# A change to a kernel

A Trainium2 kernel in raw Bass. Each change is traced through the code before it is run; then its result is given, and at the end why.

## The inputs

From the reference program:

~~~python
D_MODEL = 2048
BATCH = 1
SEQ = 128
DEPTH = 1
DEC_BATCH = 1
DEC_SEQ = 128
PAST_LEN = 128
GRID_W = 64
NORM_EPS = 1e-6
M_HEADS = 4
M_QK = 128
M_V = 256
M_CHUNK = 64
M_QK_W = M_HEADS * M_QK
M_V_W = M_HEADS * M_V
M_GATES = 4 * M_HEADS
A_HEADS = 16
A_KV = 4
A_GROUP = A_HEADS // A_KV
A_HD = 64
A_Q_W = A_HEADS * A_HD
A_KV_W = A_KV * A_HD
WINDOW = 128
ROPE_THETA = 10000.0
D_FF = 5632
N_MOD = 9
IN_SIZES = (M_QK_W, M_QK_W, M_V_W, M_V_W, M_GATES, A_Q_W, A_KV_W, A_KV_W, D_MODEL, D_MODEL)
IN_COLS = 2 * M_QK_W + 2 * M_V_W + M_GATES + A_Q_W + 2 * A_KV_W + 2 * D_MODEL
kernel_name = 'hybrid_mlstm_swa_flow_step'
~~~

The reference program's inputs, by name, type and shape:

~~~text
x_prompt: float32 [1, 128, 2048]
x_sample: float32 [1, 128, 2048]
cache_attn_k: float32 [1, 1, 128, 4, 64]
cache_attn_v: float32 [1, 1, 128, 4, 64]
state_mlstm_C: float32 [1, 1, 2, 4, 256, 128]
state_mlstm_n: float32 [1, 1, 2, 4, 128]
state_mlstm_m: float32 [1, 1, 2, 4]
c: float32 [1, 2048]
c_ctx: float32 [2048]
ada_w: float32 [1, 2048, 18432]
ada_b: float32 [1, 18432]
norm_ffn1_w: float32 [1, 2048]
ffn1_wi: float32 [1, 2048, 11264]
ffn1_wo: float32 [1, 5632, 2048]
norm_mix_w: float32 [1, 2048]
w_in: float32 [1, 2048, 8720]
mlstm_gate_b: float32 [1, 16]
mlstm_norm_w: float32 [1, 1024]
attn_q_norm_w: float32 [1, 64]
attn_k_norm_w: float32 [1, 64]
attn_sink: float32 [1, 16]
w_proj_m: float32 [1, 1024, 2048]
w_proj_a: float32 [1, 1024, 2048]
w_out: float32 [1, 2048, 2048]
norm_ffn2_w: float32 [1, 2048]
ffn2_wi: float32 [1, 2048, 11264]
ffn2_wo: float32 [1, 5632, 2048]
~~~

## The kernel

This version passes the check below. Parts that the changes do not touch are left out, as marked.

~~~python
from contextlib import ExitStack
import numpy as np
import concourse.bass as bass
from concourse import mybir
F32 = mybir.dt.float32
F32R = mybir.dt.float32r
ALU = mybir.AluOpType
ACT = mybir.ActivationFunctionType
AX = mybir.AxisListType
P = 128
D = 2048
KD = D // P
GROUPS = 2
CTX, LAT = 0, 1
TOK = GROUPS * P
CH = 512
NCH = D // CH
D_FF = 5632
FCH = D_FF // CH
MH, MQK, MV = 4, 128, 256
AH, AKV, HD = 16, 4, 64
NMOD = 9
EPS = 1e-6
GRID_W = 64
NEG = -3.0e38
# ... lines 26 to 34 left out
NG = 4 * MH
IN_GM = ZCH * CH + NG
U_F1 = 0
FFN_UNITS = 16 + (FCH - 1) * 24 + 8
U_IN = U_F1 + FFN_UNITS
# ... lines 40 to 46 left out
RAW, SPL = 4, 4
SH1, SC1, G1, SH2, SC2, G2, SH3, SC3, G3 = range(NMOD)
# ... lines 49 to 59 stand in the diff
    c = np.zeros((P, C_W), np.float32)
    s, t = np.arange(P)[:, None], np.arange(P)[None, :]
    c[:, C_ID:C_ID + P] = s == t
# ... lines 63 to 81 left out
        self.eng, self.sem, self.n = eng, sem, 0
    def __call__(self, *instructions):
        for ins in instructions:
# ... lines 85 to 87 left out
def build(nc, I, O):
    ctx = ExitStack()
    with ctx:
        def sem(name):
            return ctx.enter_context(nc.semaphore(name))
        def sems(name, n):
            return [sem(f"{name}{i}") for i in range(n)]
        BASE = (nc.sbuf_base + 63) // 64 * 64
        top = [BASE]
        def place(name, shape, dt=F32, at=None):
            if at is not None:
                top[0] = at
            size = 4 * int(np.prod(shape[1:]))
            t = nc.alloc_sbuf_tensor_at(name, shape, dt, offset=top[0])
            top[0] += (size + 31) // 32 * 32
            assert top[0] <= 229344, (name, top[0])
            return t
# ... lines 105 to 111 left out
        cst = place("cst", [P, C_W])
        adacols = place("adacols", [P, NMOD * KD, GROUPS])
        ctile = place("ctile", [P, KD, 32])
        normw = place("normw", [P, 3, KD])
        acol = place("acol", [P, KD, GROUPS])
# ... lines 117 to 123 stand in the diff
        acc = place("acc", [P, GROUPS, D])
        AFTER_ACC = top[0]
        ada_x = place("ada_x", [P, 2, 4, CH], at=SLOT)
# ... lines 127 to 132 left out
        Z = place("Z", [P, GROUPS, ZW], at=SLOT)
        SCR = top[0]
        ada_w_sb = place("ada_w_sb", [P, 4, 4, CH])
# ... lines 136 to 141 stand in the diff
        ada_bias = place("ada_bias", [P, 2, CH])
# ... lines 143 to 172 left out
        n0_rows = place("n0_rows", [2 * MH, P])
# ... lines 174 to 179 stand in the diff
        CT = place("CT", [P, 2 * MH, MV + 1], at=SCR + 16480)
        c_new = place("c_new", [P, 2, MH * 2, MQK], at=SCR + 16480)
        qkT = place("qkT", [P, 4, MH, P], at=SCR + 16480 + 8256)
# ... lines 183 to 189 left out
        kTz_lat = place("kTz_lat", [P, AKV, 2, 2 * P], at=SCR + 16480)
        qT = place("qT", [P, GROUPS, AH // 2, P], at=SCR + 16480 + 8256 + 2048)
        probT = place("probT", [P, 2, CH])
# ... lines 193 to 198 stand in the diff
        mix = place("mix", [P, GROUPS, D], at=SLOT + 16384)
        n_new = place("n_new", [2, MH * P], at=SCR + 16480 + 8256)
        ps = nc.alloc_psum_tensor("ps", [P, 8, CH], F32)
        gate_dram = nc.dram_tensor("gate_dram", (3, KD, GROUPS, P), F32).ap()
        ident = cst[:, C_ID:C_ID + P]
        raw_landed = sems("raw_landed", RAW)
        hi_ready, lo_ready, units_done = sem("hi_ready"), sem("lo_ready"), sem("units_done")
        cst_landed, rows_landed, x_landed = sem("cst_landed"), sem("rows_landed"), sem("x_landed")
# ... lines 207 to 213 stand in the diff
        gT_ps, gT_ready, ada_blk_ready, ada_T_done = sem("gT_ps"), sem("gT_ready"), sem("ada_blk_ready"), sem("ada_T_done")
        ctile_zeroed = sem("ctile_zeroed")
        bias_zeroed, xm_act, acol_ready = sem("bias_zeroed"), sem("xm_act"), sem("acol_ready")
# ... lines 217 to 219 left out
        norm_ps, xm_ready, xT_hi_ready, xT_lo_ready = sem("norm_ps"), sem("xm_ready"), sem("xT_hi_ready"), sem("xT_lo_ready")
# ... lines 221 to 259 left out
        def landed(c, q):
            if q > 1:
                return 16 * (c + 1)
            return 16 * (c + 1 - min(3, (c - 1) // 2 if c > 1 else 0)) if isinstance(c, int) else 16 * (c - 2)
# ... lines 264 to 269 left out
            def ada_load(n, tiles=range(4)):
                c = PRE_CHUNKS[n]
                if 0 in tiles:
                    at_least(sp, ada_rows_done, n - 1)
                    src = I["ada_b"][0:1, c * CH:(c + 1) * CH].broadcast_to([GROUPS, CH])
                    sp.dma_start(ada_bias[0:GROUPS, n % 2, :], src).then_inc(bias_landed[n % 2], 16)
                for q in tiles:
                    w = I["ada_w"][0].rearrange("(q k p) n -> q p k n", k=4, p=P)[q]
                    if n in (3, 5, 7) and q < 2:
                        at_least(sp, ada_used, 4 * n + q - 7 if n > 3 else 0)
                        sp.dma_start(ada_x[:, q, :, :], w[:, :, c * CH:(c + 1) * CH]).then_inc(ada_x_landed[q], 16)
                    else:
                        at_least(sp, ada_used, 4 * n + q - (7 if n in (4, 6, 8) and q < 2 else 3))
                        sp.dma_start(ada_w_sb[:, q, :, :], w[:, :, c * CH:(c + 1) * CH]).then_inc(ada_landed[q], 16)
# ... lines 284 to 354 left out
        def _(pool):
# ... lines 356 to 373 left out
            for d in range(2):
                pool.dma_start(m0_row[32 * d + MH:32 * d + 2 * MH, :],
                             I["state_mlstm_m"][0, 0, d].rearrange("(h a) -> h a", a=1)).then_inc(misc_landed, 16)
            def gate_load(r):
                for g in range(GROUPS):
                    row = gate_dram[r].rearrange("(a k) g p -> g a k p", a=1)[g]
                    pool.dma_start(gate_bc[:, g, :].rearrange("q (k p) -> q k p", p=P),
                                   row.broadcast_to([P, KD, P])).then_inc(gate_landed, 16)
            def gate_store(r, at):
                pool.dma_start(gate_dram[r].rearrange("k g p -> (k g) p"), gate_rows[:, at, :]).then_inc(gate_stored, 16)
# ... lines 384 to 386 left out
            pool.wait_ge(ada_used, 4 * (ADA_PRE + 2 * (FCH - 1)))
# ... lines 388 to 394 stand in the diff
            pool.dma_start(O["new_mlstm_m"][0, 0:1, 1, :], mt[0:1, 1, 0:MH]).then_inc(state_stored, 16)
# ... lines 396 to 405 left out
            chain = Chain(pool, pool_chain)
# ... lines 407 to 413 left out
            for h0, h1 in ((0, AH), (AH, HN)):
# ... lines 415 to 422 left out
                ins = pool.tensor_tensor(z, z, head_tmp[:, 0:n, :], ALU.add)
                if h0 == 0:
                    chain(ins)
            ins.then_inc(rope_done, 1)
# ... lines 427 to 430 left out
            pool.dma_start(m_normw[:], all_rows(I["mlstm_norm_w"], MH * MV)).then_inc(mnorm_landed, 16)
            pool.wait_ge(mnorm_landed, 16)
            for c in range(2):
                pool.wait_ge(z_copied, ZCH - 1 + c)
                zo = Z[:, :, ZO + c * CH:ZO + (c + 1) * CH]
                ins = pool.tensor_tensor(zo, zo, m_normw[:, c * CH:(c + 1) * CH].unsqueeze(1).to_broadcast([P, GROUPS, CH]), ALU.mult)
# ... lines 437 to 450 stand in the diff
        def _(pe):
            def ada_q(c, q):
# ... lines 453 to 457 left out
                else:
                    pe.wait_ge(ada_landed[q], landed(c, q))
# ... lines 460 to 463 left out
                mm.then_inc(ada_used, 1)
            def ada_acc(c):
                for q in range(4):
                    ada_q(c, q)
            def vec_direct(c):
                pe.wait_ge(ada_rows_done, c)
                pe.wait_ge(ada_landed[0], landed(c, 0))
# ... lines 471 to 487 stand in the diff
                for b in range(4):
                    mm = pe.matmul(ps[32 * b:32 * b + 32, 7, 0:P], cst[:, C_SEL:C_SEL + 32],
                                   ada_rows_sb[:, b * P:(b + 1) * P], start=True, stop=True)
                mm.then_inc(ada_sel_done, 1)
            def ada_T(c):
                pe.wait_ge(ada_blk_ready, c + 1)
                pe.transpose(ps[:, 7, P:2 * P], ada_rows_sb[:, 0:P], ident).then_inc(ada_T_done, 1)
# ... lines 495 to 532 left out
            def x_chunk(us, ux, banks, between=None, stage=None):
                for k in range(8):
                    if stage is not None:
                        pe.wait_ge(xT_lo_ready, 8 * stage + k + 1)
                        if k == 0:
                            pe.wait_ge(xm_act, 8 * stage + 1)
                    unit(us + k, ux, xT_hi, xT_lo, 2 * k, banks, k == 0, k == 7)
                    if between:
                        between(k)
# ... lines 542 to 546 left out
            def ffn(f, u0, stage):
# ... lines 548 to 671 left out
                if f == 0:
# ... lines 673 to 690 stand in the diff
                    gate_T((G3,))
                    step(FCH - 1)
                def end_between(n):
                    if n == 0:
# ... lines 695 to 702 stand in the diff
            ada_sel(0)
            ada_T(0)
# ... lines 705 to 710 left out
            pe.wait_ge(ada_cols_done, 2)
            norm0(range(7, 8))
# ... lines 713 to 730 stand in the diff
                    mm = pe.matmul(ps[0:2 * NG, 4, 0:TOK], wg[:, k, :, :].rearrange("p a n -> p (a n)"), xT[:, k, :],
                                   start=(k + half == 0), stop=(k == KD - 1 and half == 1))
# ... lines 733 to 748 left out
            def scan_T():
# ... lines 750 to 752 left out
                pe.transpose(ps[:, 4, 40:40 + 2 * MH], n0_rows[:], cst[0:2 * MH, C_ID:C_ID + 2 * MH]).then_inc(mT_ps, 1)
            def m_last():
                pe.wait_ge(m_ready, 1)
                for d in range(2):
                    last = (P - 1, 0)[d]
# ... lines 758 to 760 left out
            for v in range(16):
# ... lines 762 to 785 stand in the diff
                    m_last()
# ... lines 787 to 921 left out
            def mixed_T(j):
# ... lines 923 to 936 left out
                                          Z[:, g, o:o + P], ident)
# ... lines 938 to 944 stand in the diff
                    pe.wait_ge(z_copied, {8: 5, 16: 6, 32: 7}[b])
# ... lines 946 to 1007 left out
            for j in range(8):
# ... lines 1009 to 1011 left out
                if j == 4:
                    pe.wait_ge(gm_used, NCH)
                if j == 6:
                    pe.wait_ge(mix_ready, NCH)
# ... lines 1016 to 1020 left out
            for n in range(NCH):
                if n >= 2:
                    pe.wait_ge(x_updated, NCH + n - 1)
                for k in range(8 if n < NCH - 1 else 4):
# ... lines 1025 to 1030 stand in the diff
                if g == CTX:
# ... lines 1032 to 1035 left out
        def _(act):
            chain = Chain(act, act_chain)
            def split(us, ux):
                if isinstance(ux, int) and us + ux >= U_END:
                    return
                slot = (us // 2) % RAW
                if us % 2 == 0:
                    act.wait_ge(raw_landed[slot], 16 * (us // 2 // RAW + 1) + ux * 2)
                at_least(act, units_done, us + ux - SPL + 1)
                half = us % 2
                act.copy(w_hi[:, us % SPL, :, :], raw_w[:, slot, 2 * half:2 * half + 2, :]).then_inc(hi_ready, 1)
            def ada_load(c, par, tiles=range(4), macs=None):
                src = I["ada_b"][0:1, bass.ds(c * CH, CH)].broadcast_to([GROUPS, CH])
                if 0 in tiles:
                    at_least(act, ada_rows_done, c - 1)
                    act.dma_start(ada_bias[0:GROUPS, par, :], src).then_inc(bias_landed[par], 16)
                for q in tiles:
                    w = I["ada_w"][0].rearrange("(q k p) n -> q p k n", k=4, p=P)[q]
                    if macs is None:
                        at_least(act, ada_used, 4 * c + q - 3)
# ... lines 1056 to 1061 stand in the diff
                if before:
# ... lines 1063 to 1071 left out
            def norm0_quarter(q):
# ... lines 1073 to 1079 left out
                for b in range(2):
                    for g in range(GROUPS):
                        k = 4 * q + 2 + b
                        ins = act.activation(xm[:, k, g * P:(g + 1) * P], xm[:, k, g * P:(g + 1) * P], ACT.Identity,
                                             scale=acol[:, k, g:g + 1], bias=adacols[:, SH1 * KD + k, g:g + 1])
# ... lines 1085 to 1122 left out
            def ffn(f, u0):
# ... lines 1124 to 1130 left out
                def ffn_in(i, us, ux, ada=None, last=False, g3=None):
                    first = isinstance(i, int) and i == 0
                    for k in range(16):
                        if not isinstance(i, int) or k or i:
                            split(us + k + AHEAD, ux)
# ... lines 1136 to 1143 stand in the diff
                            ada_load(ada + 2, 0, (1,), (i - 2) * VEC1 + 8)
# ... lines 1145 to 1149 left out
                def step(i, ux, last=False, g3=None):
                    ffn_in(i, u0 + 16, ux, 2 * i + ADA_PRE - 2 if f == 0 else None, last, g3)
                    for k in range(8):
                        split(u0 + 32 + k + AHEAD, ux)
                        if f == 0:
                            if k == 0:
                                ada_load(2 * i + ADA_PRE, 0, (0,))
                            if k == 3 and not last:
                                ada_load(2 * i + ADA_PRE, 0, (2,), (i - 2) * VEC1 + 16)
                            if k == 6 and not last:
                                ada_load(2 * i + ADA_PRE, 0, (3,))
# ... lines 1161 to 1219 left out
            act.dma_start(cst[:], I["consts"]).then_inc(cst_landed, 16)
            for n, name in enumerate(("c_ctx", "c", "norm_ffn1_w", "norm_mix_w", "norm_ffn2_w")):
# ... lines 1222 to 1227 stand in the diff
            act.wait_ge(ctile_zeroed, 1)
            act.activation(ctile[:, :, 0:GROUPS].rearrange("p k g -> p g k"),
# ... lines 1230 to 1249 left out
            def evict(n):
                c, banks = Z_ORDER[n], (0, 2, 0, 2, 6, 6, 6, 4, 6)[n]
                act.wait_ge(units_done, U_IN + 8 * n + 8)
# ... lines 1253 to 1260 left out
                act.activation(dst, src, ACT.Sigmoid if c in (4, 5) else ACT.Copy).then_inc(z_copied, 1)
# ... lines 1262 to 1269 stand in the diff
                    act.activation(den[:], exp_negm[:], ACT.Ln, bias=1.0).then_inc(softplus_ready, 1)
                if v == 28:
                    act.wait_ge(mt_ready, 1)
                    act.activation(exp_negm[:], mt[:].rearrange("p d c -> p (d c)"), ACT.Exp, scale=-1.0).then_inc(exps_ready, 1)
# ... lines 1274 to 1279 left out
            def decays_of(i):
# ... lines 1281 to 1283 left out
                for hd in range(MH):
                    ins = act.activation(decays[:, i % 2, hd, :], ps[:, 4 + i % 2, hd * P:(hd + 1) * P], ACT.Exp,
                                         bias=apad[:, d, g * MH + hd:g * MH + hd + 1], scale=-1.0)
# ... lines 1287 to 1293 left out
            def exps(i):
# ... lines 1295 to 1297 left out
                for c in range(heads):
                    col = 4 * i + c if i < 4 else AH + 2 * (i - 4) + c
                    ins = act.activation(prob[:, i % 2, c * keys:(c + 1) * keys], ps[:, i % 2, c * keys:(c + 1) * keys],
                                         ACT.Exp, bias=neg_max[:, col:col + 1], accum_out=row_sum[:, col:col + 1])
                ins.then_inc(prob_ready, 1)
# ... lines 1303 to 1305 left out
            def mixed_hi(j):
# ... lines 1307 to 1314 stand in the diff
                        act.copy(qkT[:, n, :, :].rearrange("p h t -> p (h t)"), ps[:, n, :]).then_inc(qkT_copied_act, 1)
# ... lines 1316 to 1364 left out
            def blocks_hi(hi, src_ps, done):
                for j in range(8):
                    act.wait_ge(src_ps, j + 1)
                    act.copy(hi[:, 2 * j:2 * j + 2, :].rearrange("p a t -> p (a t)"), ps[:, j, :]).then_inc(done, 1)
# ... lines 1369 to 1374 stand in the diff
                        act.activation(sgm[:], ps[:, 0:2, :], ACT.Sigmoid).then_inc(sgm_ready, 1)
# ... lines 1376 to 1382 stand in the diff
                split(U_OUT + k + AHEAD, 0)
                if k % 8 == 4 and k > 8:
                    n = k // 8 - 1
                    act.wait_ge(x_updated, NCH + n + 1)
# ... lines 1387 to 1397 left out
        def _(dve):
            chain = Chain(dve, dve_chain)
            def split(us, ux):
                if isinstance(ux, int) and us + ux >= U_END:
                    return
                slot, half = (us // 2) % RAW, us % 2
# ... lines 1404 to 1406 left out
            def ada_rows(c, par, uses):
                dve.wait_ge(ada_used, 4 * c + 4)
                dve.wait_ge(bias_landed[par], uses)
                at_least(dve, ada_T_done, c)
                dve.tensor_tensor(ada_rows_sb[:], ps[:, 6, :], ada_bias[:, par, :], ALU.add).then_inc(ada_rows_done, 1)
# ... lines 1412 to 1415 left out
            def ada_blk(c):
                dve.wait_ge(ada_sel_done, c + 1)
                dve.tensor_copy(ada_rows_sb[:, 0:P], ps[:, 7, 0:P]).then_inc(ada_blk_ready, 1)
            def ada_cols(c):
                dve.wait_ge(ada_T_done, c + 1)
# ... lines 1421 to 1426 stand in the diff
                    acol[:], adacols[:, sc * KD:(sc + 1) * KD, :], 1.0,
                    normw[:, s, :].unsqueeze(2).to_broadcast([P, KD, GROUPS]), ALU.add, ALU.mult).then_inc(acol_ready, 1)
            def variance(s, g, squares):
                dve.wait_ge(sumsq_ready, 2 * NCH * s + squares)
                chain(dve.tensor_reduce(small[:, 8 + g:9 + g], small[:, 4 * g:4 * g + NCH], AX.X, ALU.add))
                dve.tensor_scalar(small[:, 10 + g:11 + g], small[:, 8 + g:9 + g], 1.0 / D, EPS, ALU.mult, ALU.add).then_inc(var_ready, 1)
# ... lines 1433 to 1494 left out
            def ffn(f, u0):
# ... lines 1496 to 1500 left out
                def hT_lo_last():
                    for a in range(2):
                        dve.wait_ge(hT_hi_ready, (FCH + 1) * f + FCH + a)
# ... lines 1504 to 1523 stand in the diff
                        if k or not first:
# ... lines 1525 to 1527 left out
                        if ada is not None:
                            if k == 0:
                                ada_blk(ada - 1)
                            if k == 4:
                                ada_cols(ada - 1)
                                ada_rows(ada, 0, 8 * ada + 16)
                            if k == 8:
# ... lines 1535 to 1541 stand in the diff
                            if not first:
                                dve.wait_ge(hT_ps, FCH * f + i)
                            dve.tensor_tensor(h[:], sg[:], ps[:, 2:4, :], ALU.mult).then_inc(h_done, 1)
                def ffn_out(j, us, ux, ada=None, g3=None):
                    for k in range(8):
                        split(us + k + AHEAD, ux)
                        if ada is not None:
# ... lines 1549 to 1551 left out
                            if k == 6:
                                ada_rows(ada + 1, 1, 8 * ada + 16)
# ... lines 1554 to 1566 stand in the diff
                            banks = 4 if n % 2 == 0 else 2
                            dve.wait_ge(units_done, us + ux + k + 1)
                            dve.wait_ge(acc_done, 45 * f + 4 * j + n + 1)
                            dve.tensor_tensor(acc[:, :, c], acc[:, :, c], ps[:, banks:banks + 2, :], ALU.add).then_inc(acc_done, 1)
                def ffn_end(us):
                    done = 45 * f + 4 * (FCH - 1) + 1
# ... lines 1573 to 1583 left out
                    def third(g):
                        c = cols[2]
                        ins = dve.tensor_tensor(acc[:, g, c], acc[:, g, c], ps[:, 4 + g, :], ALU.add)
# ... lines 1587 to 1674 left out
                if f == 0:
                    with dve.Fori(2, FCH) as i:
# ... lines 1677 to 1683 stand in the diff
                    step(FCH - 1)
                ffn_end(u0 + 16 + 24 * (FCH - 1))
            dve.memset(ada_bias[:], 0.0).then_inc(bias_zeroed, 1)
            dve.memset(ctile[:], 0.0).then_inc(ctile_zeroed, 1)
            dve.wait_ge(ctile_zeroed, 1)
            dve.memset(ctile[:, 0, 16:17], 1.0).then_inc(one_ready, 1)
# ... lines 1690 to 1692 left out
            for t in scan:
                ins = dve.memset(t[:], NEG)
# ... lines 1695 to 1701 stand in the diff
            for g in range(GROUPS):
                variance(0, g, 2 * NCH)
# ... lines 1704 to 1734 left out
            def log_forget():
                dve.wait_ge(softplus_ready, 1)
                den_v = den[:].rearrange("p (d g h) -> p d g h", d=2, g=GROUPS)
                for d in range(2):
                    ins = dve.scalar_tensor_tensor(by_dgh(lf[:])[:, d], f_pre[:, d], 0.0, den_v[:, d], ALU.min, ALU.subtract)
                ins.then_inc(lf_ready, 1)
            def gate_sums():
# ... lines 1742 to 1744 left out
                for d in range(2):
                    ins = dve.tensor_tensor(by_dgh(apad[:, :, 0:GROUPS * MH])[:, d], i_pre[:, d], b_v[:, d], ALU.subtract)
# ... lines 1747 to 1755 left out
            def maxima_cols():
# ... lines 1757 to 1759 left out
                dve.tensor_tensor(mt[:], bcol[:], mcol[:], ALU.add).then_inc(mt_ready, 1)
            def key_weights():
                dve.wait_ge(m_last_ps, 1)
# ... lines 1763 to 1771 stand in the diff
                if v == 17:
# ... lines 1773 to 1781 left out
                if v == 27:
# ... lines 1783 to 1794 stand in the diff
                chain(dve.tensor_reduce(stat[:, 0, HN * g + h0:HN * g + h0 + n], head_tmp[:, 0:n, :], AX.X, ALU.add))
# ... lines 1796 to 1857 left out
            def normalised(g):
# ... lines 1859 to 1862 left out
                dve.tensor_tensor(Z[:, g, ZAQ:ZAK].rearrange("p (h d) -> p h d", d=HD),
                                  ps[:, 4:6, :].rearrange("p a (h d) -> p (a h) d", d=HD),
                                  stat[:, 2, 0:AH].unsqueeze(2).to_broadcast([P, AH, HD]), ALU.mult).then_inc(ha_ready, 1)
# ... lines 1866 to 1871 left out
            for b in range(64):
# ... lines 1873 to 1876 left out
                if b == 46:
# ... lines 1878 to 1884 stand in the diff
                        dve.wait_ge(qkT_ps, n + 1)
# ... lines 1886 to 1970 left out
                if b == 63:
# ... lines 1972 to 1975 left out
                    dve.tensor_tensor(mix[:, :, 0:CH], sgm[:], sga0, ALU.add).then_inc(mix_ready, 1)
            def blocks_lo(lo, hi, hi_done, done):
                for j in range(8):
                    dve.wait_ge(hi_done, j + 1)
                    dve.tensor_tensor(lo[:, 2 * j:2 * j + 2, :].rearrange("p a t -> p (a t)"), ps[:, j, :],
                                      hi[:, 2 * j:2 * j + 2, :].bitcast(F32).rearrange("p a t -> p (a t)"),
                                      ALU.subtract).then_inc(done, 1)
# ... lines 1983 to 1988 stand in the diff
                        dve.tensor_tensor(sgm[:], sgm[:], ps[:, 4:6, :], ALU.mult).then_inc(gm_used, 1)
                    if k == 23:
                        dve.wait_ge(units_done, U_MERGE + 24 + ux)
                        dve.wait_ge(sga_ready, n + 1)
# ... lines 1993 to 2004 stand in the diff
# ... lines 2005 to 2008 left out
                dve.tensor_tensor(x[:, :, c], x[:, :, c], y_tmp[:], ALU.add).then_inc(x_updated, 1)
            dve.wait_ge(ctx_done, 3)
            chain(dve.tensor_tensor(y_tmp[:, CTX, :], ps[:, 2, :], gate_bc[:, CTX, c], ALU.mult))
            dve.tensor_tensor(x[:, CTX, c], x[:, CTX, c], y_tmp[:, CTX, :], ALU.add).then_inc(x_ctx, 1)
# ... lines 2013 to 2028 left out
def kernel(**inputs):
# ... lines 2030 to 2032 left out
    arrays, I, O = {}, {}, {}
# ... lines 2034 to 2036 left out
        I[name] = nc.dram_tensor(f"in_{name}", a.shape, F32, kind="ExternalInput").ap()
    for name, shape in OUTPUTS:
        O[name] = nc.dram_tensor(f"out_{name}", shape, F32, kind="ExternalOutput").ap()
# ... lines 2040 to 2042 left out
~~~

## The check

Each version is built for the chip and then run in the instruction-level simulator with its race detector on. The run must end, and the outputs must be finite and agree with the reference within bounds. A version can fail by a data race, a semaphore race, a deadlock, NaN or inf, wrong values, a read of memory that it has not written, or a refusal by the build. The simulator fills memory that was never written with NaN and refuses most reads of bytes that still belong to an earlier tile. The race detector takes semaphore waits and drains, with what follows from them, as order. Queue order serves between TensorE's matmuls and transposes, except in the row-tile case below; on another engine it does not order a compute instruction's write after an earlier compute instruction's read, whatever the distance. It also counts as data races, when nothing orders them, two engines on one PSUM bank and 32-partition quadrant, reads included; two matmuls from different row tiles of one tiling mode into one bank and quadrant; and two Pool instructions in which different Q7 cores both read or both write the same 16 partitions, the cores being counted from each operand's start partition. A wait on an engine's compute instruction covers its earlier compute instructions. Most reads of SBUF or PSUM bytes last written under another tensor's name are refused, padding included.

## Change 1, to the kernel above

~~~diff
--- before.py
+++ after.py
@@ -49,11 +49,22 @@
 ADA_PRE = 8
 PRE_CHUNKS = [v * 4 + q for q in range(4) for v in (SC1, SH1)] + [4 * G1]
 QT = 6
-VEC1, VEC2 = 20, 28
+VCH = 4 * SC3
+VEC1, VEC = 20, 2 * KD
+VEC_Z = (FCH - 2) * VEC1
+VEC_M = VEC_Z + VEC
+VEC_F2 = VEC_M + 3 * VEC
 MACS1 = {8: (0,), 9: (1, 2), 10: (3, 4), 11: (5, 6), 12: (7, 8), 13: (9, 10), 14: (11, 12), 16: (13, 14), 17: (15,), 18: (16, 17), 19: (18,), 20: (19,)}
-MACS2 = {6: (0,), 7: (1,), 8: (2,), 9: (3,), 10: (4,), 11: (5,), 12: (6,), 13: (7,), 14: (8,), 16: (9,), 18: (10,), 20: (11,), 22: (12, 13),
-         25: (14,), 26: (15,), 27: (16,), 28: (17,), 29: (18,), 30: (19,), 31: (20,), 32: (21,), 33: (22,), 34: (23,), 35: (24,),
-         36: (25,), 37: (26,), 38: (27,)}
+def macs_at(*counts):
+    table, n = {}, 0
+    for slot, many in counts:
+        table[slot] = tuple(range(n, n + many))
+        n += many
+    assert n == VEC
+    return table
+MACS_Z = macs_at(*((v, 2 if v % 2 == 0 else 1) for v in range(2, 23)), (23, 0))
+MACS_M = macs_at(*((v, 2 if v in (1, 3, 4, 6, 8, 9, 11, 13, 14, 16) else 1) for v in range(19)), (20, 1), (21, 1), (22, 1))
+MACS2 = macs_at(*((v, 1) for v in range(6, 15)), (16, 1), (18, 1), (20, 1), (22, 2), *((v, 1) for v in range(25, 33)), *((v, 2) for v in range(33, 37)), (37, 1), (38, 1))
 C_ID, C_TRI, C_MASK, C_COS, C_SIN, C_SEL, C_TWO = 0, 128, 384, 640, 704, 768, 800
 C_W = 816
 def shape_constants():
@@ -117,7 +128,7 @@
         small = place("small", [P, 64])
         gates = place("gates", [P, GROUPS, NG])
         ROWS = top[0]
-        colrows = place("colrows", [80, P])
+        colrows = place("colrows", [112, P])
         diag = place("diag", [P, GROUPS, P], at=ROWS)
         gate_rows = place("gate_rows", [2 * KD, 2, P], at=ROWS)
         SLOT = top[0]
@@ -136,6 +147,7 @@
         AFTER_ADA = top[0]
         vec_acc = place("vec_acc", [P, GROUPS, CH], at=SLOT + 32768)
         assert top[0] <= SCR
+        ada_m = [place("ada_m0", [P, 4, CH], at=SLOT + 8192)]
         gate_bc = place("gate_bc", [P, GROUPS, D], at=SCR + 16384)
         y_tmp = place("y_tmp", [P, GROUPS, CH], at=SCR + 32768 + 4096)
         top[0] = AFTER_ADA
@@ -174,6 +186,7 @@
         stat = place("stat", [P, 3, 2 * (AH + AKV)])
         row_sum = place("row_sum", [P, 2 * AH])
         neg_max = place("neg_max", [P, 2 * AH])
+        biascol = place("biascol", [P, 2 * KD])
         hstat = small[:, 16:48].rearrange("p (a c) -> p a c", a=4)
         num = place("num", [P, NC, MV + 1], at=SCR)
         c_raw = place("c_raw", [P, 2 * MH * 2, MQK], at=SCR)
@@ -193,6 +206,8 @@
         assert top[0] <= END
         hcT_hi = place("hcT_hi", [P, KD, TOK], F32R, at=SCR + (W_AT - SCR) % 256)
         hcT_lo = place("hcT_lo", [P, KD, TOK], F32R)
+        ada_m.append(place("ada_m1", [P, 4, CH]))
+        vec_m = [vec_acc, place("vec_m1", [P, GROUPS, CH]), place("vec_m2", [P, GROUPS, CH])]
         sgm = place("sgm", [P, GROUPS, CH], at=SLOT)
         sga = place("sga", [P, GROUPS, CH])
         sga0 = Z[:, LAT, 0:GROUPS * CH].rearrange("p (g c) -> p g c", g=GROUPS)
@@ -207,7 +222,8 @@
         cols_ps, cond_silu, zeroed = sem("cols_ps"), sem("cond_silu"), sem("zeroed")
         ada_landed, bias_landed = sems("ada_landed", 4), sems("bias_landed", 2)
         ada_x_landed = sems("ada_x_landed", 2)
-        one_ready, mac_done = sem("one_ready"), sem("mac_done")
+        one_ready, mac_done, ada_summed = sem("one_ready"), sem("mac_done"), sem("ada_summed")
+        ada_m_landed = sems("ada_m_landed", 2)
         ada_used, ada_rows_done = sem("ada_used"), sem("ada_rows_done")
         ada_sel_done, ada_cols_done = sem("ada_sel_done"), sem("ada_cols_done")
         sumsq_ready, var_ready, root_ready, diag_ready = sem("sumsq_ready"), sem("var_ready"), sem("root_ready"), sem("diag_ready")
@@ -388,7 +404,8 @@
             gate_load(0)
             pool.wait_ge(gate_rows_ready, FCH - 1)
             gate_store(1, 0)
-            pool.wait_ge(ada_used, 4 * 4 * G3)
+            pool.wait_ge(mac_done, VEC_M)
+            pool.wait_ge(ada_used, 4 * VCH)
             pool.dma_start(c_raw[:], I["state_mlstm_C"][0, 0].rearrange("d h (a p) k -> p (d h a) k", p=P)).then_inc(c_landed, 16)
             pool.wait_ge(mt_ready, 1)
             pool.dma_start(O["new_mlstm_m"][0, 0:1, 0, :], mt[P - 1:P, 0, 0:MH]).then_inc(state_stored, 16)
@@ -437,14 +454,13 @@
             ins.then_inc(zo_ready, 1)
             pool.wait_ge(mix_ready, NCH)
             pool.memset(acc[:], 0.0).then_inc(acc_done, 1)
-            pool.memset(ada_bias[:], 0.0).then_inc(bias_zeroed, 1)
             pool.wait_ge(units_done, U_OUT)
             pool.wait_ge(gate_stored, 32)
             gate_load(1)
             pool.wait_ge(gate_rows_ready, FCH)
             gate_store(2, 0)
             pool.wait_ge(gate_stored, 48)
-            pool.wait_ge(ada_used, 4 * NMOD * NCH)
+            pool.wait_ge(mac_done, VEC_F2 + 4 * VEC)
             pool.wait_ge(x_updated, 2 * NCH)
             gate_load(2)
         @blk.tensor
@@ -471,17 +487,24 @@
                 for j in range(4):
                     mm = pe.matmul(ps[32 * j:32 * j + 32, 6, :], ctile[:, j, :], ada_w_sb[:, 0, j, :], start=True, stop=False)
                 mm.then_inc(ada_used, 1)
-            def vec_sum(c, done, first):
-                if first:
-                    pe.wait_ge(ada_rows_done, c)
+            def vec_sum(c, done):
                 pe.wait_ge(ada_landed[3], landed(c, 3))
                 pe.wait_ge(mac_done, done)
                 flat = ctile[:].rearrange("p k c -> p (k c)")
                 for j in range(2):
-                    pe.matmul(ps[32 * j:32 * j + 32, 6, :], flat[:, 16 - j:48 - j], vec_acc[:, j, :], start=first, stop=True)
+                    pe.matmul(ps[32 * j:32 * j + 32, 6, :], flat[:, 16 - j:48 - j], vec_acc[:, j, :], start=False, stop=True)
                 for j in range(2, 4):
-                    mm = pe.matmul(ps[32 * j:32 * j + 32, 6, :], ctile[:, 12 + j, :], ada_w_sb[:, 3, j, :], start=first, stop=True)
-                mm.then_inc(ada_used, 4 if first else 3)
+                    mm = pe.matmul(ps[32 * j:32 * j + 32, 6, :], ctile[:, 12 + j, :], ada_w_sb[:, 3, j, :], start=False, stop=True)
+                mm.then_inc(ada_used, 3)
+            def column_sums(c, accs, done):
+                pe.wait_ge(ada_cols_done, c)
+                pe.wait_ge(mac_done, done)
+                for n, vec in enumerate(accs):
+                    for b in range(4):
+                        for g in range(GROUPS):
+                            at = 8 * n + 2 * b + g
+                            mm = pe.matmul(ps[:, 6, at:at + 1], vec[:, g, b * P:(b + 1) * P], ctile[:, 0, 16:17], start=True, stop=True)
+                mm.then_inc(ada_summed, len(accs))
             def ada_sel(c):
                 pe.wait_ge(ada_rows_done, c + 1)
                 at_least(pe, ada_cols_done, c)
@@ -673,18 +696,13 @@
                     with pe.Fori(2, FCH) as i:
                         def between(n):
                             if n == 2:
-                                vec_sum(2 * i + ADA_PRE - 1, (i - 1) * VEC1, False)
+                                vec_sum(2 * i + ADA_PRE - 1, (i - 1) * VEC1)
                         step(i, between, 2 * i + ADA_PRE - 2)
                 else:
                     with pe.Fori(1, 5) as t:
-                        c = t + 4 * G3 - 1
                         def between(n):
                             if n == 0:
-                                vec_sum(c, t * VEC2 + (FCH - 2) * VEC1, True)
-                            if n == 1:
-                                ada_sel(c)
-                            if n == 2:
-                                ada_T(c)
+                                column_sums(t + 4 * G3 - 1, [vec_acc], t * VEC + VEC_F2)
                         step(2 * t)
                         step(2 * t + 1, between)
                     pe.wait_ge(ada_cols_done, 4 * NMOD)
@@ -695,8 +713,8 @@
                         ada_T(ADA_PRE + 2 * (FCH - 1) - 1)
                 ffn_out(FCH - 1, u0 + 16 + 24 * (FCH - 1), 0, True, end_between if f == 0 else None)
             pe.wait_ge(cst_landed, 16)
-            pe.wait_ge(rows_landed, 80)
-            pe.transpose(ps[:, 0, 0:80], colrows[:, :], cst[0:80, C_ID:C_ID + 80]).then_inc(cols_ps, 1)
+            pe.wait_ge(rows_landed, 96)
+            pe.transpose(ps[:, 0, 0:112], colrows[:, :], cst[0:112, C_ID:C_ID + 112]).then_inc(cols_ps, 1)
             pe.wait_ge(cond_silu, 1)
             pe.wait_ge(one_ready, 1)
             ada_acc(0)
@@ -713,18 +731,7 @@
             ffn(0, U_F1, 0)
             norm(1)
             for m in range(2):
-                def between(k):
-                    a = 4 * SC3 + m
-                    if k == 3:
-                        if m == 0:
-                            pe.wait_ge(xm_ready, 12)
-                            pe.wait_ge(xm_act, 12)
-                        ada_acc(a)
-                    if k == 5:
-                        ada_sel(a)
-                    if k == 6:
-                        ada_T(a)
-                x_chunk(U_IN + 8 * m, 0, 2 * m, between, 1 if m == 0 else None)
+                x_chunk(U_IN + 8 * m, 0, 2 * m, None, 1 if m == 0 else None)
             pe.wait_ge(wg_ready, 1)
             for k in range(KD):
                 for half, xT in enumerate((xT_hi, xT_lo)):
@@ -762,24 +769,19 @@
                 if v % 8 == 0:
                     pe.wait_ge(z_copied, v // 8 + 1)
                 unit(U_IN + 16 + v, 0, xT_hi, xT_lo, 2 * (v % 8), 2 * (v // 8), v % 8 == 0, v % 8 == 7)
-                a = 4 * SC3 + 2 + v // 8
                 if v == 0:
                     gate_values()
                 if v == 1:
-                    pe.wait_ge(ada_cols_done, 4 * SC3 + 2)
+                    pe.wait_ge(ada_cols_done, VCH)
                     gate_T((G2,))
-                if v in (3, 11):
-                    ada_acc(a)
                 if v == 4:
                     gate_sums()
                 if v == 5:
                     pe.wait_ge(gate_rows_ready, FCH - 1)
-                if v in (5, 13):
-                    ada_sel(a)
-                if v in (6, 14):
-                    ada_T(a)
                 if v == 7:
                     gate_rows_T()
+                if v == 8:
+                    column_sums(VCH, [vec_acc], VEC_M)
                 if v == 10:
                     scan_T()
                 if v == 12:
@@ -938,7 +940,7 @@
                 mm.then_inc(hcT_ps, 1)
             qk_T(0)
             qk_T(1)
-            pe.wait_ge(ada_cols_done, 4 * G3)
+            pe.wait_ge(ada_cols_done, VCH + 1)
             for b in range(64):
                 k = b % 8
                 if b in (8, 16, 32):
@@ -1025,6 +1027,8 @@
                     if n == 0:
                         pe.wait_ge(mixT_lo_ready, min(k + 2, 8))
                     unit(U_OUT + 8 * n + k, 0, xT_hi, xT_lo, 2 * k, 2 * (n % 2), k == 0, k == 7)
+                    if n == 1 and k == 1:
+                        column_sums(VCH + 1, vec_m, VEC_F2)
             for g in range(GROUPS):
                 for k in range(4, 8):
                     mm = unit(U_OUT + 24 + k, 0, xT_hi, xT_lo, 2 * k, 2, False, k == 7, groups=(g,))
@@ -1056,6 +1060,11 @@
                     else:
                         act.wait_ge(mac_done, macs)
                     act.dma_start(ada_w_sb[:, q, :, :], w[:, :, bass.ds(c * CH, CH)]).then_inc(ada_landed[q], 16)
+            def ada_vec(c, tiles, landed, quarters, done):
+                act.wait_ge(mac_done, done)
+                for q in quarters:
+                    w = I["ada_w"][0].rearrange("(q k p) n -> q p k n", k=4, p=P)[q]
+                    act.dma_start(tiles[q], w[:, :, bass.ds(c * CH, CH)]).then_inc(landed[q], 16)
             squares = []
             def sumsq(s, n, g):
                 before = [i for i, (t, h) in enumerate(squares) if h == g]
@@ -1136,8 +1145,7 @@
                         if not first and k == (2 if isinstance(i, int) and i == 1 else 0):
                             hT_hi_of(i - 1)
                         if g3 is not None and k == 0:
-                            act.wait_ge(bias_zeroed, 2)
-                            ada_load(g3, 0)
+                            ada_vec(g3, [ada_w_sb[:, q, :, :] for q in range(4)], ada_landed, range(4), (g3 - 4 * G3) * VEC + VEC_F2)
                         if ada is not None and k == 4:
                             ada_load(ada + 1, 1, (1, 2, 0, 3))
                         if ada is not None and k == 13:
@@ -1222,6 +1230,7 @@
                 src = I[name].rearrange("(k p) -> k p", p=P) if len(I[name].shape) == 1 else \
                     I[name].rearrange("a (k p) -> (a k) p", p=P)
                 act.dma_start(colrows[16 * n:16 * n + 16, :], src).then_inc(rows_landed, 16)
+            act.dma_start(colrows[80:112, :], I["ada_b"][0:1, VCH * CH:].rearrange("a (k p) -> (a k) p", p=P)).then_inc(rows_landed, 16)
             act.dma_start(x[:, CTX, :], I["x_prompt"][0]).then_inc(x_landed, 16)
             act.dma_start(x[:, LAT, :], I["x_sample"][0]).then_inc(x_landed, 16)
             act.wait_ge(cols_ps, 1)
@@ -1262,8 +1271,6 @@
             for v in range(32):
                 if v:
                     split(U_IN + v + AHEAD, 0)
-                if v in (4, 12, 20):
-                    ada_load(4 * SC3 + 1 + v // 8, 1 - v // 8 % 2)
                 if v == 18:
                     act.wait_ge(absf_ready, 1)
                     chain(act.activation(exp_negm[:], absf[:], ACT.Exp, scale=-1.0))
@@ -1307,8 +1314,11 @@
                 act.wait_ge(hcT_ps, j + 1)
                 act.copy(hcT_hi[:, 2 * j:2 * j + 2, :].rearrange("p a t -> p (a t)"),
                          ps[:, (0, 1, 2, 3, 2, 3, 0, 1)[j], :]).then_inc(hcT_hi_ready, 1)
+            m_tiles, m_landed = [ada_m[q % 2][:] for q in range(4)], [ada_m_landed[q % 2] for q in range(4)]
             for b in range(64):
                 split(U_B + b + AHEAD, 0)
+                if b in (60, 62):
+                    ada_vec(VCH + 1, m_tiles, m_landed, ((b - 60) // 2,), VEC_M)
                 if b == 0:
                     for n in range(2):
                         act.wait_ge(qkT_ps, n + 1)
@@ -1369,6 +1379,15 @@
             def merge(n, ux):
                 for k in range(24):
                     split(U_MERGE + k + AHEAD, ux)
+                    base = VEC_M + (n - 1) * VEC
+                    if k == 6:
+                        ada_vec(VCH + n, m_tiles, m_landed, (2,), base + 8)
+                    if k == 11:
+                        ada_vec(VCH + n, m_tiles, m_landed, (3,), base + 16)
+                    if k == 16 and n < NCH - 1:
+                        ada_vec(VCH + n + 1, m_tiles, m_landed, (0,), base + 24)
+                    if k == 23 and n < NCH - 1:
+                        ada_vec(VCH + n + 1, m_tiles, m_landed, (1,), base + VEC)
                     if k == 7:
                         act.wait_ge(units_done, U_MERGE + 8 + ux)
                         act.wait_ge(mix_ready, n)
@@ -1376,7 +1395,7 @@
                     if k == 15:
                         act.wait_ge(units_done, U_MERGE + 16 + ux)
                         act.activation(sga[:], ps[:, 2:4, :], ACT.Sigmoid).then_inc(sga_ready, 1)
-            with act.Fori(1, NCH) as n:
+            for n in range(1, NCH):
                 merge(n, n * 24)
             blocks_hi(xT_hi, mixT_ps, mixT_hi_ready)
             for k in range(8 * NCH - 3):
@@ -1421,6 +1440,29 @@
                 at = PRE_CHUNKS[c] if isinstance(c, int) and c < ADA_PRE else c
                 dve.tensor_copy(adacols[:, bass.ds(4 * at, 4), :],
                                 ps[:, 7, P:2 * P].rearrange("p (b x) -> p b x", x=32)[:, :, 0:GROUPS]).then_inc(ada_cols_done, 1)
+            def sum_cols(c, many=1):
+                dve.wait_ge(ada_summed, c + many - VCH)
+                dve.tensor_tensor(adacols[:, bass.ds(4 * c, 4 * many), :],
+                                  ps[:, 6, 0:8 * many].rearrange("p (b g) -> p b g", g=GROUPS),
+                                  biascol[:, bass.ds(4 * c - 4 * VCH, 4 * many)].unsqueeze(2).to_broadcast([P, 4 * many, GROUPS]),
+                                  ALU.add).then_inc(ada_cols_done, many)
+            def products(table, k0, c, base, v, tiles=None, sems=None, counts=None, acc=vec_acc):
+                for n in table.get(v, ()):
+                    k, g = k0 + n // 2, n % 2
+                    q, j = k // 4, k % 4
+                    if g == 0 and (j == 0 or n == 0):
+                        if tiles:
+                            dve.wait_ge(sems[q], counts[q])
+                        else:
+                            dve.wait_ge(ada_landed[q], landed(c, q))
+                    w = tiles[q][:, j, :] if tiles else ada_w_sb[:, q, j, :]
+                    scale = ctile[:, k, g:g + 1]
+                    if n < 2:
+                        ins = dve.tensor_scalar(acc[:, g, :], w, scale, None, ALU.mult)
+                    else:
+                        dve.wait_ge(mac_done, base + n - 1)
+                        ins = dve.scalar_tensor_tensor(acc[:, g, :], w, scale, acc[:, g, :], ALU.mult, ALU.add)
+                    ins.then_inc(mac_done, 1)
             def scale(s, sc):
                 dve.wait_ge(ada_cols_done, 4 * (sc + 1))
                 dve.scalar_tensor_tensor(
@@ -1504,20 +1546,8 @@
                         dve.tensor_tensor(hT_lo[:, 2 * a:2 * a + 2, :].rearrange("p b t -> p (b t)"), ps[:, 4 + a, :],
                                           hT_hi[:, 2 * a:2 * a + 2, :].bitcast(F32).rearrange("p b t -> p (b t)"),
                                           ALU.subtract).then_inc(hT_lo_ready, 1)
-                def products(table, k0, c, base, v):
-                    for n in table.get(v, ()):
-                        k, g = k0 + n // 2, n % 2
-                        q, j = k // 4, k % 4
-                        if g == 0 and (j == 0 or n == 0):
-                            dve.wait_ge(ada_landed[q], landed(c, q))
-                        scale = ctile[:, k, g:g + 1]
-                        if n < 2:
-                            ins = dve.tensor_scalar(vec_acc[:, g, :], ada_w_sb[:, q, j, :], scale, None, ALU.mult)
-                        else:
-                            dve.wait_ge(mac_done, base + n - 1)
-                            ins = dve.scalar_tensor_tensor(vec_acc[:, g, :], ada_w_sb[:, q, j, :], scale, vec_acc[:, g, :],
-                                                           ALU.mult, ALU.add)
-                        ins.then_inc(mac_done, 1)
+                def g3_products(c, base, v):
+                    products(MACS2, 0, c, base, v, [ada_w_sb[:, q, :, :] for q in range(4)], ada_landed, [landed(c - 3, q) for q in range(4)])
                 def ffn_in(i, us, ux, ada=None, g3=None):
                     first = isinstance(i, int) and i == 0
                     for k in range(16):
@@ -1535,7 +1565,7 @@
                                 ada_blk(ada)
                             products(MACS1, 4, ada + 1, (i - 2) * VEC1, k)
                         if g3:
-                            products(MACS2, 0, g3[1], g3[2], g3[0] + k)
+                            g3_products(g3[1], g3[2], g3[0] + k)
                         if k == 15:
                             dve.wait_ge(units_done, us + ux + 16)
                             dve.wait_ge(silu_done, FCH * f + i + 1)
@@ -1554,13 +1584,9 @@
                             products(MACS1, 4, ada + 1, (j - 1) * VEC1, 16 + k)
                         if g3:
                             v, c, base = g3
-                            products(MACS2, 0, c, base, v + 16 + k)
-                            if v and k == 2:
-                                ada_rows(c, 0, (c - 15) * 16)
+                            g3_products(c, base, v + 16 + k)
                             if v and k == 4:
-                                ada_blk(c)
-                            if v and k == 6:
-                                ada_cols(c)
+                                sum_cols(c)
                         if k % 2:
                             n = k // 2
                             c = slice(n * CH, (n + 1) * CH)
@@ -1677,7 +1703,7 @@
                         step(i, 2 * i + ADA_PRE - 2)
                 else:
                     with dve.Fori(1, 5) as t:
-                        c, base = t + 4 * G3 - 1, (t - 1) * VEC2 + (FCH - 2) * VEC1
+                        c, base = t + 4 * G3 - 1, (t - 1) * VEC + VEC_F2
                         step(2 * t, g3=(0, c, base))
                         step(2 * t + 1, g3=(24, c, base))
                     gates_copy((G3,), FCH)
@@ -1695,7 +1721,8 @@
             ins.then_inc(zeroed, 1)
             dve.wait_ge(cols_ps, 1)
             dve.wait_ge(cond_silu, 1)
-            chain(dve.tensor_copy(normw[:].rearrange("p s k -> p (s k)"), ps[:, 0, 32:80]))
+            chain(dve.tensor_copy(normw[:].rearrange("p s k -> p (s k)"), ps[:, 0, 32:80]),
+                  dve.tensor_copy(biascol[:], ps[:, 0, 80:112]))
             ada_rows(0, 0, 16)
             ada_blk(0)
             ada_cols(0)
@@ -1763,9 +1790,11 @@
                 for d in range(2):
                     dve.tensor_tensor(wk[:, :, d], apad[:, d, 0:MH], ps[:, 5, 4 * d:4 * d + 4], ALU.subtract).then_inc(wk_arg, 1)
             for v in range(32):
-                a = 4 * SC3 + v // 8
                 if v:
                     split(U_IN + v + AHEAD, 0)
+                products(MACS_Z, 0, VCH, VEC_Z, v)
+                if v == 26:
+                    sum_cols(VCH)
                 if v == 16:
                     dve.wait_ge(gT_ps, 1)
                     dve.tensor_copy(gT[:], ps[0:2 * NG, 4, 0:TOK]).then_inc(gT_ready, 1)
@@ -1783,12 +1812,6 @@
                     maxima_cols()
                 if v == 29:
                     key_weights()
-                if v % 8 == 4:
-                    ada_rows(a, a % 2, 16 * (a // 2 + 1))
-                if v % 8 == 6:
-                    ada_blk(a)
-                if v % 8 == 7:
-                    ada_cols(a)
             def head_squares(g, h0, n):
                 z = Zqk[:, g, h0 * HD:(h0 + n) * HD].rearrange("p (h d) -> p h d", d=HD)
                 chain(dve.tensor_tensor(head_tmp[:, 0:n, :], z, z, ALU.mult))
@@ -1878,7 +1901,6 @@
                     normalised(CTX)
                 split(U_B + b + AHEAD, 0)
                 if b == 0:
-                    dve.wait_ge(ada_used, 4 * 4 * G3)
                     dve.tensor_copy(CT[:, :, MV:MV + 1].rearrange("p n a -> p (n a)"), ps[:, 4, 40:40 + 2 * MH]).then_inc(CT_copied, 1)
                 if b == 1:
                     for n in range(2, 4):
@@ -1983,6 +2005,9 @@
             def merge(n, ux):
                 for k in range(24):
                     split(U_MERGE + k + AHEAD, ux)
+                    products(MACS_M, 0, VCH + n, VEC_M + (n - 1) * VEC, k, [ada_m[0], ada_m[1], ada_m[0], ada_m[1]],
+                             [ada_m_landed[0], ada_m_landed[1], ada_m_landed[0], ada_m_landed[1]],
+                             [32 * n - 16, 32 * n - 16, 32 * n, 32 * n], vec_m[n - 1])
                     if k == 19:
                         dve.wait_ge(units_done, U_MERGE + 20 + ux)
                         dve.wait_ge(sgm_ready, n + 1)
@@ -1993,12 +2018,14 @@
                         dve.tensor_tensor(sga[:], sga[:], ps[:, 6:8, :], ALU.mult).then_inc(ga_used, 1)
                         dve.wait_ge(ga_used, n + 1)
                         dve.tensor_tensor(mix[:, :, bass.ds(n * CH, CH)], sgm[:], sga[:], ALU.add).then_inc(mix_ready, 1)
-            with dve.Fori(1, NCH) as n:
+            for n in range(1, NCH):
                 merge(n, n * 24)
             blocks_lo(xT_lo, xT_hi, mixT_hi_ready, mixT_lo_ready)
             for n in range(NCH):
                 for k in range(8 if n < NCH - 1 else 5):
                     split(U_OUT + 8 * n + k + AHEAD, 0)
+                    if n == 1 and k == 4:
+                        sum_cols(VCH + 1, 3)
                 c = slice(n * CH, (n + 1) * CH)
                 if n == NCH - 1:
                     scale(2, SC3)
~~~

### Trace

1. The hunks in order.
- Constants: VCH = 28, VEC = 32, VEC_Z = 180, VEC_M = 212, VEC_F2 = 308, with tables MACS_Z, MACS_M and MACS2.
- Tiles: `colrows` grows to 112 rows. New tiles are `ada_m0`, `ada_m1`, `vec_m1`, `vec_m2` and `biascol`.
- Semaphores: `ada_summed` and `ada_m_landed`.
- Pool: waits move from `ada_used` to `mac_done`, and one `ada_bias` memset goes.
- PE: `column_sums` into bank 6. The ada work of chunks 28..35 goes, with its waits.
- ACT: `ada_vec` loads, the bias load, and merge unrolled in Python.
- DVE: `sum_cols`, a shared `products`, merge unrolled, and the wait on `ada_used` at b == 0 removed.

2. Table sums. MACS_Z has 11 even slots with 2 and 10 odd slots with 1, so 32. MACS_M has 19 + 10 + 3 = 32. MACS2 has 9 + 3 + 2 + 8 + 8 + 2 = 32. FFN1 gives 9 trips of 20, so 180. Each `assert n == VEC` holds.

3. Bias columns. `ada_b[0:1, 14336:]` holds 4096 values, 32 rows of 128, for `colrows[80:112]`. Five loads plus this one give `rows_landed` 96. The transpose writes `ps[:, 0, 0:112]`, and DVE copies 80:112 after `cols_ps` and `cond_silu`. The bytes of `biascol` have a writer. Its address follows `neg_max`; the tiles around it are left out, so an overlay during FFN1 cannot be decided.

4. Does the Z phase stall? PE issues unit U_IN+24 (its v == 8) and then waits for `mac_done` 212, reached at DVE v == 22. DVE splits unit U_IN+22+AHEAD there, and a split waits for `units_done` of about AHEAD+19 above U_IN. AHEAD is left out, but with SPL = 4 it cannot usefully exceed 4, giving 23, and PE has finished 25. DVE v == 26 then waits for `ada_summed` 1. No cycle shows.

5. Chunk 28 in `ada_w_sb`: tiles 0 and 1 are loaded at FFN1 step 10. The load of tiles 2 and 3 is left out. DVE waits for `landed(28, q)`, the count the removed `ada_acc(28)` used: 416 for q < 2 and 464 otherwise.

6. May CT overwrite the tile without the removed wait? CT covers SCR+16480..24704, inside bytes that DVE's own products read. Queue order would not serve on DVE. `sum_cols(VCH)` waits for `ada_summed`, which PE raises after `pe.wait_ge(mac_done, done)` with 212, so the reads are ordered before b == 0. ACT's qkT copy follows `qkT_ps`, issued by PE after the same wait. Pool's `c_raw` waits for 212 itself.

7. Does `vec_acc` clash with Z? It is at SLOT+32768..36864. By widths Z is 2 × 4612 × 4 bytes, so that would be LAT columns 3580..4603, attention chunks 7 and 8 and the end of chunk 6. Z_ORDER is left out. The V columns and q/k needed at the start of B point to mLSTM chunks first, and Pool's `z_copied` waits put ZO last. PE's units after the first one of n = 3 come after the sum, so `units_done` orders the evictions from n = 3 on.

8. Bank 6. PE writes columns 0..7 after `ada_cols_done` 28, so the last `ada_rows` read is over. DVE reads at v == 26, and PE waits for `ada_cols_done` 29 before the b loop uses bank 6. In U_OUT n == 1, k == 1, units use banks 0..3, and `mixT_lo_ready` 8 frees bank 6. Every sum is a single matmul with `start=True` and `stop=True`. The Trainium skill on PSUM says a first matmul clears bits rather than data, so neighbouring finished columns survive.

9. Were the removed `xm_ready` and `xm_act` 12 waits needed? `x_chunk` m = 0 waits for `xT_lo_ready` 16 by its k = 7, which needs every xm block. Units of m = 1 in banks 2 and 3 come later, so nothing is exposed.

10. Merge streaming. First trip: q0 is issued at b = 60 and q1 at b = 62. ACT k = 6 needs 212+8, and MACS_M reaches 8 at v = 4. k = 11 needs 16, reached at v = 9; k = 16 needs 24, at v = 14; k = 23 needs 32, at v = 22. DVE needs q2 at v = 10 and q3 at v = 15, both after their issue. Counts for n = 1 are 16, 16, 32, 32; n = 2: 48, 48, 64, 64; n = 3: 80, 80, 96, 96. Is one semaphore shared by flights dangerous? Each next load on it waits for macs that followed the previous landing. It closes.

11. Memory in merge. `sgm` and `sga` fill SLOT..8192, `ada_m0` 8192..16384, `mix` 16384..32768, `vec_acc` to 36864: exact neighbours. `ada_m0` overlays CTX columns of Z that `mixed_T` reads, and the load at b = 60 carries only a trivial `mac_done` wait. ACT's `mixed_hi` waits for `hcT_ps`. Units b = 60..63 consume the attention half of hcT, so its last call should precede b = 60, but its slot is left out. `ada_m1`, `vec_m1` and `vec_m2` follow `hcT_lo`, reaching about SCR+49152 plus padding, with no comparison to END; the neighbours there are left out too.

12. `y_tmp` (SCR+36864) overlaps `ada_m1`. Its first write comes after `mixT_hi_ready`, which follows PE's wait for `mix_ready` NCH, raised by DVE after the last products. Ordered.

13. Three-chunk sum: `ada_summed` 1+3 = 4 = 29+3−28. Columns 8n+2b+g fill 0..23, viewed as 12 × 2, bias 4..15. `ada_cols_done` becomes 32, which `scale(2, SC3)` expects.

14. FFN2. t = 1, c = 32: loads wait for 308, q2 expects 16·30 and q0 16·27, one beyond chunk 28. PE waits for 340 and `ada_cols_done` 32; DVE waits for `ada_summed` 5. t = 2 loads wait for 340. t = 4 ends at 436, `ada_cols_done` 36, matching `4 * NMOD` and Pool's last wait on `mac_done`. `vec_acc` is reused only after `sum_cols`.

15. Unrolling merge: ux = 24n is 12 pairs, 3 laps of RAW, so 48 = 2·24 holds; `bass.ds` takes an integer. The dropped `bias_zeroed` 2 wait protected only `ada_bias`, no longer used there.

16. Weighing. All printed counts agree, and no printed fault stands. The riskiest new access is the `ada_m0` load at b = 60 over Z, closed by ACT's `hcT_ps` waits if, as the consumers imply, they come first. Next are the late tiles and `biascol` among unseen neighbours. The forecast is a pass, with doubt on placement.

Verdict before the run: it passes the check (chance of passing: 72 in 100).

### Result

The version failed with a semaphore race.

~~~text
SemaphoreRace: The program ends on core 0 but no engine of the core is ordered after these semaphore increments. Wait for each on core 0 before the program ends (a plain Pool drain also waits for Pool's own DMAs):
  semaphore $117 bias_landed0: Activation (I-7486) (incremented it to 240)
~~~

## Trying a fix

The message names Activation's increment of `bias_landed0` to 240, the fifteenth load on it: even chunks 0 to 28 at 16 each. In FFN1 step 10, ACT's `ada_load(2 * i + ADA_PRE, 0, (0,))` brings tile 0 of chunk 28 and also its bias. The change takes that bias from `biascol` and deletes `ada_rows(a, a % 2, 16 * (a // 2 + 1))`, whose wait for chunk 28 was 240. The last wait left on this semaphore is `ada_rows(26, 0, 224)`, so nothing waits for the final load. Chunk 27's 224 on `bias_landed1` is still waited for. A repair must drop the dead load and keep tile 0. A wait for 240 would keep a transfer nobody reads. `last`, which likely marks step 10, selects it.

~~~diff
--- before.py
+++ after.py
@@ -1049,7 +1049,7 @@
                 half = us % 2
                 act.copy(w_hi[:, us % SPL, :, :], raw_w[:, slot, 2 * half:2 * half + 2, :]).then_inc(hi_ready, 1)
-            def ada_load(c, par, tiles=range(4), macs=None):
+            def ada_load(c, par, tiles=range(4), macs=None, bias=True):
                 src = I["ada_b"][0:1, bass.ds(c * CH, CH)].broadcast_to([GROUPS, CH])
-                if 0 in tiles:
+                if 0 in tiles and bias:
                     at_least(act, ada_rows_done, c - 1)
                     act.dma_start(ada_bias[0:GROUPS, par, :], src).then_inc(bias_landed[par], 16)
@@ -1162,5 +1162,5 @@
                         if f == 0:
                             if k == 0:
-                                ada_load(2 * i + ADA_PRE, 0, (0,))
+                                ada_load(2 * i + ADA_PRE, 0, (0,), bias=not last)
                             if k == 3 and not last:
                                 ada_load(2 * i + ADA_PRE, 0, (2,), (i - 2) * VEC1 + 16)
~~~

`bias_landed0` now ends at 224, which `ada_rows(26, 0, 224)` awaits. The skipped wait for `ada_rows_done` 27 loses no order: tile 0 still waits for `ada_used` 109, raised by `vec_direct(27)` after that same wait. Tile counts 416 and 464 do not move. The risks are a left-out call that sets `last` otherwise, and a second fault in the new tiles' placement or values. The message lists only one semaphore, which favours a pass. Chance of passing: 85 in 100.

The patched version passed the check.

The run confirms that skipping the last bias load removes the semaphore race; the patched version was not run on a chip. The patch cures the fault for the check: it drops a transfer that nothing reads, with ACT's wait for `ada_rows_done` before it, and adds no order. The change keeps all its parts. The reading of `last` rested on a left-out call, and the pass agrees with it.

## Why change 1 failed

The rule comes from the message: some engine must be ordered after every DMA's increment before the program ends. Before the change, the wait inside `ada_rows` for its bias gave that order.

For a chip, the orphan's bytes are never used as bias. `qkT`, `qT`, `probT` and later `ada_m1` reuse parts of `ada_bias`, but the first four chunks of the input projection lie before their first write, against about 2 µs of fixed cost on the Trainium skill's DMA page.

On a chip. Only the checker objects to this; by the code and the pages no harm to the result on a chip follows (not run).

The trace in hindsight. Step 5 stopped short. It noted that "tiles 0 and 1 are loaded at FFN1 step 10" and took up `landed(28, q)`, but not the other DMA of the same call, `act.dma_start(ada_bias[0:GROUPS, par, :], src).then_inc(bias_landed[par], 16)`. Step 1 had listed PE's ada work as removed "with its waits", but its list for DVE left out the deleted `ada_rows`. Step 15 called the bias buffer "no longer used there", which is true for FFN2 but leaves out FFN1's last load. The trace never asked whether that load left together with its reader.

Setting the k == 0 branch, which has no `not last`, against the deleted `ada_rows` would have shown the surplus. Step 16's "All printed counts agree" was therefore false, and so was "no printed fault stands": `bias_landed` was never totalled. The tile counts of step 5 and the FFN2 counts of step 14 hold.

To carry over. When a change deletes a wait on a DMA's semaphore, such as that of the consumer of a prefetched DMA, total the increments and the highest remaining wait of that semaphore, and see that some engine is still ordered after every increment. Include the loads that an earlier phase issues in advance for it.
